# A change to a kernel

A Trainium2 kernel in raw Bass. Each change is traced through the code before it is run; then its result is given, and at the end why.

## The inputs

From the reference program:

~~~python
D_MODEL = 1024
BATCH = 1
SEQ = 256
DEPTH = 1
N_HEADS = 8
HEAD_DIM = 64
ATTN_WIDTH = N_HEADS * HEAD_DIM
MOBA_BLOCK = 256
MOBA_TOPK = 3
MOBA_Q_CHUNK = 64
POOL_WINDOWS = (2, 4, 8, 16)
POOL_GROUPS = len(POOL_WINDOWS)
POOL_WIDTH = D_MODEL // 2
POOL_GROUP_WIDTH = POOL_WIDTH // POOL_GROUPS
N_BRANCHES = 2
IN_WIDTH = 3 * ATTN_WIDTH + POOL_WIDTH + N_BRANCHES * D_MODEL
REL_BUCKETS = 32
REL_MAX_DIST = 128
N_EXPERT_GROUPS = 4
EXPERTS_PER_GROUP = 8
N_EXPERTS = N_EXPERT_GROUPS * EXPERTS_PER_GROUP
EXPERT_TOPK = 2
D_EXPERT = D_MODEL // 2
N_MOD = 6
EPS = 1e-6
NEG_INF = -1e30
DEPTH_2 = 2
HGRN_WIDTH = D_MODEL // 4
HGRN_HEADS = HGRN_WIDTH // HEAD_DIM
HGRN_CHUNK = 64
FOURIER_WIDTH = D_MODEL // 4
FOURIER_GROUPS = FOURIER_WIDTH // HEAD_DIM
ATTN_WIDTH_2 = D_MODEL // 2
ATTN_HEADS = ATTN_WIDTH_2 // HEAD_DIM
MIX_WIDTH = HGRN_WIDTH + FOURIER_WIDTH + ATTN_WIDTH_2
DILATED_PATTERNS = ((128, 1), (512, 4), (2048, 16))
ROPE_THETA = 10000.0
D_FF = 4 * D_MODEL
def setup_inputs(seed=0):
    out = dict(first_inputs(seed))
    for name, value in second_inputs(seed + 1).items():
        if name != "x":
            out[name + "_2"] = value
    return out
def setup_inputs(seed=0):
    import zlib
    import numpy as np
    out = dict(_drawn_inputs(seed))
    spreads = {}
    factors = {'norm1_g': 3.507,
     'b_gate': 8.0,
     'rel_bias': 2.692,
     'b_router_group': 8.0,
     'b_router_expert': 6.841,
     'attn_norm_w_2': 3.903,
     'hgrn_lower_bounds_2': 4.699,
     'final_norm_w_2': 2.698}
    for name, (base, spread) in spreads.items():
        noise = np.random.default_rng([zlib.crc32(name.encode()), seed]).standard_normal(out[name].shape)
        drawn = base * np.exp(spread * noise) if base else spread * noise
        out[name] = jnp.asarray(drawn.astype(out[name].dtype))
    for name, factor in factors.items():
        out[name] = (out[name] * factor).astype(out[name].dtype)
    return out
~~~

## The kernel

This version passes the check below. Parts that the changes do not touch are left out, as marked.

~~~python
import concourse.bass as bass
import concourse.mybir as mybir
import numpy as np
from concourse.alu_op_type import AluOpType as ALU
F32 = mybir.dt.float32
I32 = mybir.dt.int32
ACT = mybir.ActivationFunctionType
AX = mybir.AxisListType
P = 128
D = 1024
S = 256
KC = D // P
ST = S // P
# ... lines 14 to 19 left out
NE = GROUPS * PER_GROUP
SLOTS = 64
CAP = SLOTS
CHUNKS = 2 * S // P
DE = 512
EC = DE // P
# ... lines 26 to 33 left out
TILE = 2048
R = 12
T_ADA, T_IN, T_BRANCH, T_OUT = 24, 16, 4, 4
T_EXPERT = 6
T_LAYER = 12 + 4 + 16 + 16
N_TILES = T_ADA + T_IN + T_BRANCH + T_OUT + NE * T_EXPERT + DEPTH2 * T_LAYER
PRM = {}
# ... lines 41 to 49 left out
for _n, _w in (("ones", P), ("ident", P), ("headones", P), ("sign", 1), ("invf", 1),
# ... lines 51 to 56 left out
def constants():
    c = np.zeros((P, N_CST), np.float32)
    pos, row = np.arange(S), np.arange(P)
    def put(name, a):
        lo, hi = CST[name]
        c[:, lo:hi] = np.asarray(a, np.float64).reshape(P, hi - lo).astype(np.float32)
    put("ident", np.eye(P))
    put("ones", np.ones((P, P)))
    put("headones", (row[:, None] // DH == row[None] // DH))
    put("sign", np.where(row % DH < DH // 2, -1.0, 1.0))
    inv = np.float32(10000.0) ** (-np.arange(0, DH, 2, dtype=np.float32) / np.float32(DH))
    put("invf", inv[row % (DH // 2)])
    put("first4", np.broadcast_to(GROUPS - np.arange(GROUPS), (P, GROUPS)))
    put("first32", np.broadcast_to(NE - np.arange(NE), (P, NE)))
# ... lines 71 to 73 left out
    put("lnmask", ln.reshape(ST, P, S).transpose(1, 0, 2))
# ... lines 75 to 77 left out
    put("dft_c", np.stack(blk, 1) / np.sqrt(DH))
# ... lines 79 to 81 left out
    put("dft_t", dt)
# ... lines 83 to 90 left out
    put("hmask", m)
# ... lines 92 to 97 left out
    put("pool_a", a.reshape(4, ST, P, S).transpose(2, 0, 1, 3))
# ... lines 99 to 116 left out
    t[BUCKETS, ~past] = NEG
    return t
T_EXP = T_ADA + T_IN + T_BRANCH + T_OUT
T_LAYERS = T_EXP + NE * T_EXPERT
PAIRS = NE // 2
RX = 6
RL = 8
UPS = 14
SEVENS = UPS + 15
AHEAD, KEPT = R + RX, R + RX + 1
# ... lines 127 to 136 stand in the diff
AGAIN, FIRST_TILES = first_slots()
def expert_slot(n):
# ... lines 139 to 146 stand in the diff
        n = t % R if t < T_EXP else expert_slot(t - T_EXP) if t < T_LAYERS else (t - T_LAYERS) % RL
# ... lines 148 to 161 stand in the diff
        "ex_in ex_out decay pair_half_0 pair_half_1 far_out at_ready at_sum placed o_square o_scaled hg_ready q_turned k_turned rot_b rot_a rot_ready folded "
        "last_recip last_root h_last score_max score_exp prob_ready hid_ready relu_done first_product sum_ready sum_used diff_ready x_down two_added").split()
class Count:
    def __init__(self, sem):
        self.sem, self.n = sem, 0
    def up(self, ins):
        ins.then_inc(self.sem, 1)
        self.n += 1
        return ins
class Use:
    def __init__(self, n, use, ap):
        self.n, self.use, self.ap = n, use, ap
class G:
    def __init__(self, nc, ctx, dram, out):
# ... lines 176 to 178 left out
        self.slot_filled = [sem(f"slot_filled_{i}") for i in range(R + RX + 2)]
# ... lines 180 to 182 left out
        self.at = {}
# ... lines 184 to 188 left out
        self.ring = [fix(f"ring{i}", TILE) for i in range(R)]
# ... lines 190 to 202 left out
        self.bank = [ctx.enter_context(nc.psum_tensor(f"bank{i}", [P, 512], F32)) for i in range(8)]
# ... lines 204 to 211 left out
    def p(self, name, a=0, n=None):
        lo, hi = PRM[name]
        return self.prm[:, lo + a:(lo + a + n) if n is not None else hi]
    def c(self, name, a=0, n=None):
        lo, hi = CST[name]
        if name == "hmask":
            return self.pool_a[:, a:a + n]
        return self.cst[:, lo + a:(lo + a + n) if n is not None else hi]
    def take(self, e, key, n=None):
        if n is None:
            n = self.cycle[self.turn % len(self.cycle)]
            self.turn += 1
        u = self.at[key] = Use(n, self.fills[n], self.bank[n][:, :])
# ... lines 225 to 228 left out
        if self.fills[n]:
            e.wait_ge(self.bank_free[n], self.fills[n])
    def full(self, e, *key):
        u = self.at[key]
        e.wait_ge(self.bank_full[u.n], u.use + 1)
        return u.ap
    def read(self, key, ins):
        return ins.then_inc(self.bank_free[self.at[key].n], 1)
    def evac(self, e, *key):
        u = self.at[key]
        e.wait_ge(self.bank_free[u.n], u.use + 1)
# ... lines 240 to 246 stand in the diff
            ins.then_inc(self.s["slots_freed"], 1)
            self.owed -= 1
        return ins
    def after(self, e):
        if self.step.n:
            e.wait_ge(self.step.sem, self.step.n)
class Attn:
    def __init__(self, name, number, q, k, v, add, causal, out, pbuf, ptbuf, qk_ready, v_ready, first_score):
        self.name, self.base, self.q, self.k, self.v = name, 16 * number, q, k, v
        self.add, self.causal, self.out, self.pbuf, self.ptbuf = add, causal, out, pbuf, ptbuf
# ... lines 257 to 259 left out
    def pieces(self):
        return [(kt, qt) for kt in range(ST) for qt in range(ST) if not (self.causal and kt > qt)]
def memory(g):
# ... lines 263 to 288 left out
    g.top = mod_off = max(g.top, gate_off + 4 * (D + (RX - 1) * TILE))
# ... lines 290 to 316 left out
    g.a_s = g.area("a_s", EC * 2 * SLOTS)
# ... lines 318 to 323 left out
    g.pick, g.pickw = (g.area(n, ST * 2 * SLOTS) for n in ("pick", "pickw"))
# ... lines 325 to 327 left out
    g.gy = g.area("gy", D)
    g.ring += [g.area(f"ringx{n}", TILE) for n in range(RX - 1)] + [g.pool_a]
    g.ring += [x_all[:, 2 * KC * P:4 * KC * P], g.x_t]
    assert KC * P == D == TILE // 2
# ... lines 332 to 334 left out
    g.put = g.area("put", S)
    g.h_tok = g.h_t[:, :].rearrange("p (s d) -> p s d", s=ST)
    g.iota, g.ready = g.slot_cst[:, P:2 * P], g.slot_cst[:, 2 * P:]
    g.over_act = g.gate[:, 0:1024].rearrange("p (c t) -> p c t", c=EC)
# ... lines 339 to 356 left out
    g.D = [near[:, (4 + 2 * dr) * S:(6 + 2 * dr) * S] for dr in range(2)]
# ... lines 358 to 364 left out
    g.sums = [g.ring[RL + n] for n in range(2)]
    g.cq_turned, g.ck_turned = (g.ring[RL][:, n * 4 * S:(n + 1) * 4 * S].rearrange("p (c t) -> p c t", c=4) for n in range(2))
# ... lines 367 to 369 left out
    rest = [apart(a, n) for a in (g.ring[RL + 2], g.ring[RL + 3], g.m_all[:, KC * S:2 * KC * S]) for n in range(4)]
# ... lines 371 to 396 left out
def layer_tile(l, j):
    return T_LAYERS + l * T_LAYER + j
ADA_TILES = [ada_tile(n) for n in FRONT] + [ada_tile(n) for n in range(8, T_ADA)]
OTHER_TILES = [t for t in range(T_EXP) if t not in ADA_TILES]
def slot_free(sp, g, t):
    old = BEFORE[t]
    if old < 0:
        if t < T_EXP:
            return
        if SLOT[t] == R + 5:
            g.full(sp, "dif", 3)
        elif SLOT[t] == R + 3:
            g.full(sp, "a", "m", 3)
        elif SLOT[t] == R + 2:
            g.full(sp, "pol", 3)
        elif SLOT[t] == R + 4:
            sp.wait_ge(g.s["ada_placed"], 12)
        elif SLOT[t] == KEPT:
            sp.wait_ge(g.s["x_kept"], 16)
            sp.wait_ge(g.s["squares"], SQUARES[1] + KC)
        else:
            sp.wait_ge(g.s["mixed1"], KC)
        return
    if old in ADA_TILES:
        sp.wait_ge(g.s["ada_freed"], ADA_TILES.index(old) + 1)
    elif old < T_EXP:
        sp.wait_ge(g.s["slots_freed"], OTHER_TILES.index(old) + 1)
    elif T_EXP <= old < T_LAYERS:
        n = old - T_EXP
        sp.wait_ge(g.s["col_b" if n % 2 else "col_a"], n // 2 + 1)
    else:
        sp.wait_ge(g.s["slots_freed"], len(OTHER_TILES) + old - T_LAYERS + 1)
def sp_program(sp, g):
    w = g.dram["weights"]
    sp.dma_start(g.x_t[:, :], g.dram["x"]).then_inc(g.s["x_in"], 16)
    for t in [*range(T_EXP), *(T_EXP + n for n in FIRST_TILES)]:
        if SLOT[t] == KEPT:
            sp.wait_ge(g.s["h_scaled"], 2 * KC)
# ... lines 435 to 453 stand in the diff
    sp.wait_ge(g.s["most_known"], 1)
    most = sp.value_load(g.most[0:1, 0:1])
    with sp.If(most > CAP):
        with sp.Fori(0, PAIRS) as i:
            for ex in range(2):
                sp.wait_ge(g.s["over_done"], i * 2 + (ex + 1))
                for n in range(T_EXPERT):
                    t = T_EXP + 4 * (n // 2) + 2 * (n % 2) + ex
                    sp.dma_start(g.ring[n][:, :], w[bass.ds(i * 12 + t, 1)].rearrange("a p f -> (a p) f")).then_inc(g.s["over_filled"], 16)
        sp.wait_ge(g.s["over_done"], NE + 1)
    for t in range(T_LAYERS, N_TILES):
        slot_free(sp, g, t)
        sp.dma_start(g.ring[SLOT[t]][:, :], w[t]).then_inc(g.slot_filled[SLOT[t]], 16)
# ... lines 467 to 474 left out
    last = 0 if n in (4, 6) else 1
    for k in range(last + 1):
        ins = e.matmul(u.ap[:, 0:S], g.c("ones"), sq[:, k, :], start=k == 0, stop=k == last)
# ... lines 478 to 485 left out
        ins = e.matmul(u.ap[:, 0:S], g.c("ones"), g.sq2[:, k, :], start=k == 0, stop=k == KC - 1)
# ... lines 487 to 491 left out
        ins = e.matmul(u.ap[:, n * S:(n + 1) * S], g.c("ones"), sq[:, 0, :], start=True, stop=True)
# ... lines 493 to 495 left out
def pe_chunk(e, g, key, w, j, width, kc, acts, ready, bank=None):
    u = g.take(e, key, bank)
    for k in range(kc):
        ready(k)
        ins = e.matmul(u.ap[:, 0:S], w[:, k * width + j * P:k * width + (j + 1) * P], acts[:, k, :], start=k == 0, stop=k == kc - 1)
# ... lines 501 to 504 left out
    for tt in range(ST):
# ... lines 506 to 519 left out
def pe_turn(e, g, A, c):
    for j in range(2):
        u = g.take(e, (A.name, "t", c, j))
        e.wait_ge(g.s["prob"], A.base + 4 * c + 2 * j + 2)
        for n, (kt, qt) in enumerate(A.pieces()):
            pr = A.pbuf[(4 * c + 2 * j + qt) % 8]
            ins = e.transpose(u.ap[:, n * P:(n + 1) * P], pr[:, kt * P:(kt + 1) * P], g.c("ident"))
        g.last(u, ins)
def pe_mix(e, g, A, c):
# ... lines 529 to 533 left out
    for kt in range(ST):
        for j in range(2):
# ... lines 536 to 538 left out
            if kt == 1 and j == 0:
                ins.then_inc(g.s["mix_half"], 1)
# ... lines 541 to 548 left out
def pe_ada_rows(e, g, i):
    w = g.filled(e, ada_tile(FRONT[i]))
# ... lines 551 to 559 left out
def pe_ada_pair(e, g, m, bank=None):
    u = g.take(e, ("ada", m), 6 if m < 4 else bank)
# ... lines 562 to 567 left out
    stat, acc = (g.select, g.acc_pair[0]) if m < 4 else (g.c("ones", 0, 32), g.acc_pair[m % 2])
    for q in range(4):
        ins = e.matmul(u.ap[32 * q:32 * q + 32, 0:P].rearrange("p (n t i) -> p n t i", n=2, t=2), stat, acc[:, :, :, q, :], start=True, stop=True)
# ... lines 571 to 575 left out
def ada_turned(e, g, m):
# ... lines 577 to 580 left out
    return g.at["ada", m].ap
def pe_unread(e, g, n):
    e.wait_ge(g.s["ones_set"], 1)
    twice = g.c("ones").unsqueeze(1).to_broadcast([P, 2, P])
    for i in range(n):
        e.matmul(g.bank[5][:, 0:S].rearrange("p (n t) -> p n t", n=2), g.c("ones"), twice, start=True, stop=True)
def pe_first(e, g, A):
# ... lines 588 to 590 left out
    def part(j, ks, jjs=(0, 1)):
        w = g.filled(e, in_tile(j))
# ... lines 593 to 615 left out
    part(0, (0, 1))
# ... lines 617 to 619 left out
    part(1, (0, 1))
    part(0, (2, 3))
    rows(4)
    part(1, (2, 3))
    rows(5)
    sums(2)
    part(2, (0, 1, 2, 3))
    rows(6)
    part(0, (4, 5))
    rows(7)
    part(1, (4, 5), (0,))
    sums(3)
    part(1, (4, 5), (1,))
    part(2, (4, 5))
    for j in range(3):
        part(j, (6, 7))
    g.cycle, g.turn = range(8), 6
    ready = lambda k: h_ready(e, g, 0, k)
    part(3, range(KC))
# ... lines 639 to 641 left out
    for j in range(4):
        w = g.filled(e, in_tile(4 + j))
# ... lines 644 to 650 left out
    for j in range(8):
        w = g.filled(e, in_tile(8 + j))
# ... lines 653 to 662 left out
        for tt in range(ST):
# ... lines 664 to 674 left out
    for j in range(2):
        w = g.filled(e, branch_tile(j))
# ... lines 677 to 679 left out
    for j in range(2):
        w = g.filled(e, branch_tile(2 + j))
# ... lines 682 to 686 left out
    for j in range(4):
        w = g.filled(e, branch_tile(4 + j))
# ... lines 689 to 695 left out
def pe_logits(e, g, k):
    e.wait_ge(g.s["h_scaled"], KC + k + 1)
    for tt in range(ST):
        u = g.take(e, ("z", tt), 4 + tt) if k == 0 else g.at["z", tt]
        ins = e.matmul(u.ap[:, 0:36], g.xs[:, k, tt * P:(tt + 1) * P], g.p("w_router", k * 36, 36), start=k == 0, stop=k == KC - 1)
# ... lines 701 to 704 left out
def pe_turn_tokens(e, g, n, bank):
    u = g.take(e, ("h_tok", n), bank)
    for j in range(4):
        k, tt = 4 * (n % 2) + j, n // 2
        e.wait_ge(g.s["h_scaled"], KC + k + 1)
        ins = e.transpose(u.ap[:, j * P:(j + 1) * P], g.xs[:, k, tt * P:(tt + 1) * P], g.c("ident"))
# ... lines 711 to 716 left out
        ins = e.matmul(u.ap[:, 0:512].rearrange("p (n t) -> p n t", n=4), g.c("ones"), four, start=True, stop=True)
# ... lines 718 to 725 left out
    for tt in range(ST):
        ins = e.matmul(u.ap[:, tt:tt + 1], g.sq[:, 0, tt * P:(tt + 1) * P], g.c("ones", 0, 1), start=tt == 0, stop=True, skip_group_check=True)
# ... lines 728 to 742 left out
    u = g.take(e, ("count",), 3)
    for n, (a, b) in enumerate(((g.before_0, g.before_1), (g.through_0, g.through_1))):
        e.matmul(u.ap[:, n * NE:(n + 1) * NE], ones, a, start=True, stop=False)
        ins = e.matmul(u.ap[:, n * NE:(n + 1) * NE], ones, b, start=False, stop=True)
    g.last(u, ins)
def pe_gather(e, g, bank):
    for k in range(KC):
        for tt in range(ST):
            ins = e.matmul(g.bank[bank + k // 4][:, (k % 4) * P:(k % 4 + 1) * P], g.h_tok[:, tt, k * P:(k + 1) * P],
# ... lines 752 to 771 stand in the diff
            ins.then_inc(g.s["last_scattered"], 1)
def pe_experts(e, g):
    s = g.s
    assert g.owed == 0
    for n in range(4, 8):
        g.idle(e, n)
    for n in range(2):
        g.idle(e, n)
    e.wait_ge(s["pick_ready"], 1)
    pe_gather(e, g, 0)
    for n in range(2, 4):
        g.idle(e, n)
    for p in range(PAIRS):
        tile, b = T_EXP + 12 * p, 2 * (p % 2)
        x = lambda half: lambda m, ex: g.x_s[:, 4 * half + m, ex * SLOTS:(ex + 1) * SLOTS]
        a = lambda m, ex: g.a_s[:, m * P + ex * SLOTS:m * P + (ex + 1) * SLOTS]
        if p:
            e.wait_ge(s["x_placed"], 2 * p + 4)
        for half in range(2):
            if p == 0:
                e.wait_ge(s["x_placed"], 2 * half + 2)
            pe_columns(e, g, tile + 2 * half, b, 4, x(half), half == 0, half == 1)
        if p:
            pe_scatter(e, g, p - 1, 0)
# ... lines 796 to 806 stand in the diff
        ins.then_inc(s["put_turned"], 1)
        e.wait_ge(s["a_copied"], p + 1)
        pe_columns(e, g, tile + 8, b, EC, a, True, True)
        if p < CHUNKS - 1:
            e.wait_ge(s["pick_ready"], p + 2)
            pe_gather(e, g, 2 - b)
# ... lines 813 to 819 stand in the diff
    g.over_from = e.bass.cur_bb
    e.br_cond(most > CAP, "pe_over_all", "pe_layers")
    e.bass.switch_bb("pe_layers")
def pe_over_all(e, g):
    s = g.s
    e.wait_ge(s["last_scattered"], 4)
    e.sem_inc(s["over_done"], 1)
    for n in range(4):
        for j in range(4):
            k, tt = 2 * n + j // 2, j % 2
            ins = e.transpose(g.bank[n][:, j * P:(j + 1) * P], g.h_tok[:, tt, k * P:(k + 1) * P], g.c("ident"))
        ins.then_inc(s["over_ready"], 1)
    e.wait_ge(s["over_h"], KC)
    with e.Fori(0, NE) as i:
        e.wait_ge(s["over_diag"], i * 2 + 2)
        for tt in range(ST):
            ins = e.matmul(g.bank[0][:, tt * P:(tt + 1) * P], g.c("ones"), g.over_dg[:, tt * P:(tt + 1) * P], start=True, stop=True)
# ... lines 837 to 839 left out
        for fc in range(EC):
            if fc >= 2:
                e.wait_ge(s["over_a"], i * 4 + (fc - 1))
            for which in range(2):
                b = g.bank[(fc % 2) * 2 + which]
                for k in range(KC):
                    c = (k % 4) * 512 + fc * P
                    ins = e.matmul(b[:, 0:S], g.ring[2 * which + k // 4][:, c:c + P], g.h[:, k, :], start=k == 0, stop=k == KC - 1)
                ins.then_inc(s["over_up" if which else "over_gate"], 1)
        e.wait_ge(s["over_a"], i * 4 + 4)
        for oc in range(KC):
            for k in range(EC):
                c = k * 512 + (oc % 4) * P
                ins = e.matmul(g.bank[4 + oc // 2][:, (oc % 2) * S:(oc % 2 + 1) * S], g.ring[4 + oc // 4][:, c:c + P], g.over_act[:, k, :],
# ... lines 854 to 856 left out
def pe_layer(e, g, l):
# ... lines 858 to 861 left out
    def project(tile, oc):
        w = g.filled(e, layer_tile(l, tile))
# ... lines 864 to 866 left out
    def tokens(tile, j):
        w = g.filled(e, layer_tile(l, tile))
        pe_tokens(e, g, ("av", l, j), w, g.h, ready)
        g.owed += 1
    for tile in range(2):
        w = g.filled(e, layer_tile(l, tile))
# ... lines 873 to 884 left out
    w = g.filled(e, layer_tile(l, 6))
# ... lines 886 to 901 left out
        ins = e.matmul(u.ap[:, c * S:(c + 1) * S], g.c("headones"), g.tmp4[:, c, :], start=True, stop=True)
# ... lines 903 to 905 left out
    for c in range(2):
# ... lines 907 to 909 left out
        for part in range(2):
            ins = e.matmul(u.ap[:, 0:S], g.V[:, c, part * P:(part + 1) * P], g.c("dft_t", part * S, S), start=part == 0, stop=part == 1)
# ... lines 912 to 930 left out
    for j in range(4):
        w = g.filled(e, layer_tile(l, 12 + j))
# ... lines 933 to 941 left out
    for j in range(2):
        w = g.filled(e, layer_tile(l, 16 + j))
# ... lines 944 to 951 left out
    w = g.filled(e, layer_tile(l, 18 + SEVENS))
# ... lines 953 to 966 left out
def pe_seven(e, g, l, i):
    key, b, of = seven_block(l, i)
    w = g.filled(e, layer_tile(l, 18 + i))
# ... lines 970 to 978 left out
    x, y = (g.at[(*key, n)] for n in range(2))
    e.wait_ge(g.s["diff_ready"], 5 * l + (1 if i < UPS else b + 2))
    def product(u, at, a, act, first):
        for k in range(4):
            ins = e.matmul(u.ap[:, at * P:(at + 1) * P], a[:, k, :], act[:, k, :], start=k == 0 and (of == 1 or (b == 0 and first)),
# ... lines 984 to 993 left out
    ins = product(x, 1, a12, b21, False)
    if b == of - 1:
        g.last(x, ins)
    ins = product(y, 3, a22, t4, False)
# ... lines 998 to 1000 left out
def pe_hgrn(e, g, l, dr, c):
# ... lines 1002 to 1018 left out
    for tt in range(ST):
        us = [g.take(e, ("lv", l, dr, c, tt, j)) for j in range(2)]
        for lv in range(NM):
            for j in range(2):
                lo = DH * j
                for b in range(2):
                    t = slice(tt * P + HB * b, tt * P + HB * b + HB)
# ... lines 1026 to 1032 left out
def pe_hgrn_out(e, g, l):
# ... lines 1034 to 1039 left out
    for c in range(2):
        u = g.take(e, ("o", l, c))
        for tt in range(ST):
            for far in range(2):
                for j in range(2):
                    lo, hd = DH * j, 2 * c + j
                    v = slice(hd * DH, (hd + 1) * DH)
# ... lines 1047 to 1052 left out
                    if tt == far == 1 and j == 0:
                        ins.then_inc(g.s["o_half"], 1)
# ... lines 1055 to 1073 left out
def pe_layer_turn(e, g, l, c):
    for j in range(2):
# ... lines 1076 to 1078 left out
        for kt in range(ST):
            for qt in range(ST):
                ins = e.transpose(u.ap[:, (2 * kt + qt) * P:(2 * kt + qt + 1) * P], g.prob[h % 4][:, qt * S + kt * P:qt * S + (kt + 1) * P],
                                  g.c("ident"))
        g.last(u, ins)
def pe_layer_mix(e, g, l, c):
# ... lines 1085 to 1088 left out
    for kt in range(ST):
        for j in range(2):
# ... lines 1091 to 1093 left out
            if kt == 1 and j == 0:
                ins.then_inc(g.s["mix_half"], 1)
    g.last(u, ins)
def pe_out_first(e, g, l, out):
    j = len(out)
    w = g.filled(e, layer_tile(l, 12 + j))
# ... lines 1100 to 1131 left out
def act_attention_step(e, g, A, c):
# ... lines 1133 to 1137 left out
    if 1 <= c <= 4:
        for j in range(2):
            w = len(A.pieces()) * P
# ... lines 1141 to 1143 left out
            g.read((A.name, "t", c - 1, j), e.copy(A.ptbuf[(2 * (c - 1) + j) % 4][:, 0:w], ps[:, 0:w]))
    if 2 <= c <= 5:
        ps = g.full(e, A.name, "m", c - 2)
        e.wait_ge(g.s["mix_half"], A.base // 4 + c - 1)
        g.read((A.name, "m", c - 2), e.copy(A.out[:, c - 2, :], ps[:, 0:S]))
def act_ada_rows(e, g, i):
# ... lines 1150 to 1153 left out
    g.read(("rows", i), e.copy(g.acc[i % 2], ps[:, 0:256]))
def act_first(e, g, A):
# ... lines 1156 to 1158 left out
    first = PRM["b_gate"][0]
    e.dma_start(g.prm[:, 0:first], g.dram["prm"][:, 0:first]).then_inc(s["prm_in"], 16)
# ... lines 1161 to 1180 left out
    e.dma_start(g.prm[:, first:], g.dram["prm"][:, first:]).then_inc(s["prm_late"], 16)
    e.dma_start(g.pool_a[:, :], g.dram["cst"][:, a0:a1]).then_inc(s["pool_in"], 16)
    for oc in range(8):
        ps = g.full(e, "qk", oc)
        g.read(("qk", oc), e.copy((g.q3 if oc < 4 else g.k3)[:, oc % 4, :], ps[:, 0:S]))
# ... lines 1186 to 1196 left out
        for oc in (2 * j, 2 * j + 1):
# ... lines 1198 to 1200 left out
    for gr in range(4):
        ps = g.full(e, "dif", gr)
        g.read(("dif", gr), e.copy(g.pbuf[gr], ps[:, 0:S]))
# ... lines 1204 to 1212 left out
def act_place(e, g, p):
    s = g.s
    to = {ex: g.x_s[:, :, ex * SLOTS:(ex + 1) * SLOTS] for ex in range(2)}
    if p == 0:
        e.wait_ge(s["starts_ready"], 1)
        first = e.value_load(g.start_i[0:1, 1:2], min_val=0, max_val=P * gathered_by(0) - SLOTS)
        for h in range(2):
            four = slice(4 * h, 4 * h + 4)
            e.wait_ge(s["x_dve"], h + 1)
            e.copy(to[1][:, four, :], g.x_all[:, four, bass.ds(first, SLOTS)]).then_inc(s["x_placed"], 1)
            e.copy(to[0][:, four, :], g.x_all[:, four, 0:SLOTS]).then_inc(s["x_placed"], 1)
        return
    for ex in range(2):
        first = e.value_load(g.start_i[0:1, 2 * p + ex:2 * p + ex + 1], min_val=0, max_val=P * gathered_by(p) - SLOTS)
        if p < CHUNKS:
            e.wait_ge(s["x_dve"], 2 * p + 2)
        for c in ("col_a", "col_b"):
            e.wait_ge(s[c], 6 * p - 2)
        e.copy(to[ex], g.x_all[:, :, bass.ds(first, SLOTS)]).then_inc(s["x_placed"], 1)
def act_experts(e, g):
    s = g.s
    act_place(e, g, 0)
    for p in range(PAIRS):
        b = 2 * (p % 2)
        for n in ("col_a", "col_b"):
            e.wait_ge(s[n], 6 * p + 2)
# ... lines 1239 to 1250 stand in the diff
def act_over(e, g):
    s = g.s
    e.wait_ge(s["most_known"], 1)
    most = e.value_load(g.most[0:1, 0:1])
    with e.If(most > CAP):
        for n in range(4):
            e.wait_ge(s["over_ready"], 4)
            for k in (2 * n, 2 * n + 1):
                e.activation(g.h[:, k, :], g.bank[n][:, (k % 2) * S:(k % 2 + 1) * S], ACT.Identity, bias=g.mod[:, 24 + k:25 + k]).then_inc(s["over_h"], 1)
        with e.Fori(0, NE) as i:
            e.wait_ge(s["over_cb"], i + 1)
            e.copy(g.over_cbs, g.bank[0][:, 0:S]).then_inc(s["over_cbs"], 1)
            for fc in range(EC):
                e.wait_ge(s["over_gate"], i * 4 + (fc + 1))
                e.activation(g.over_act[:, fc, :], g.bank[(fc % 2) * 2][:, 0:S], ACT.Silu).then_inc(s["over_silu"], 1)
def act_layer(e, g, l):
# ... lines 1267 to 1277 left out
    def evict(oc):
# ... lines 1279 to 1283 left out
        elif oc < 10:
            if l == 0 and oc == 8:
                e.wait_ge(s["x_out"], KC)
            g.read(("in", l, oc), e.copy(g.uT[:, oc - 8, :], ps))
        else:
            g.read(("in", l, oc), e.copy((g.cq if oc < 14 else g.ck)[:, (oc - 10) % 4, :], ps))
    def tokens(j):
        for tt in range(ST):
            ps = g.full(e, "av", l, j, tt)[:, 0:256]
            dst = g.av[:, tt, :] if j == 0 else g.cv[:, tt, (j - 1) * 256:j * 256]
            g.read(("av", l, j, tt), e.copy(dst, ps))
# ... lines 1295 to 1305 left out
    for oc in range(10, 14):
# ... lines 1307 to 1314 left out
    for oc in (2, 3):
# ... lines 1316 to 1321 left out
    D = g.D[1].rearrange("p (h s x) -> p h s x", h=4, s=ST)
    for b in range(2):
        rows = slice(HB * b, HB * b + HB)
        e.copy(AT[rows, :, :, b, :], D[rows]).then_inc(s["placed"], 1)
    tokens(1)
    o, inv = g.sg[:, 0:2, :], g.sg[:, 2:4, :]
    for c in range(2):
        ps = g.full(e, "o", l, c)[:, 0:S]
        e.wait_ge(g.s["o_half"], 2 * l + c + 1)
        g.read(("o", l, c), e.copy(o[:, c, :], ps))
        g.evac(e, "o", l, c)
        e.activation(g.tmp4[:, c, :], o[:, c, :], ACT.Square).then_inc(s["o_square"], 1)
    for c in range(2):
        ps = g.full(e, "V", l, c)[:, 0:S]
        e.wait_ge(s["ex_in"], 32 * (l + 1))
        g.read(("V", l, c), e.copy(g.V[:, c, :], ps))
# ... lines 1338 to 1341 left out
    for c in range(2):
        ps = g.full(e, "four", l, c)[:, 0:S]
        e.wait_ge(s["decay"], 32 * (l + 1))
        g.read(("four", l, c), e.copy(g.mix[:, 2 + c, :], ps))
# ... lines 1346 to 1360 left out
    for i in range(UPS):
        two = g.hid[:, 4 + 2 * i:6 + 2 * i, :]
        act_first_product(e, g, ("up7", l, i))
        g.evac(e, "up7", l, i, 1)
        e.activation(two, two, ACT.Relu).then_inc(s["relu_done"], 1)
        e.wait_ge(s["relu_done"], UPS * l + i + 1)
        e.activation(two, two, ACT.Square).then_inc(s["hid_ready"], 1)
def act_first_product(e, g, key):
    x = g.full(e, *key, 0)
    e.copy(g.one_a, x[:, 0:P]).then_inc(g.s["first_product"], 1)
# ... lines 1371 to 1384 left out
        to = q ^ 1
# ... lines 1386 to 1393 left out
def act_layer_turn(e, g, l, c):
    for h in (2 * c, 2 * c + 1):
        ps = g.full(e, "t", l, h)
        if h >= 4:
            g.full(e, "m", l, c - 2)
            e.wait_ge(g.s["mix_half"], 4 * (l + 1) + c - 1)
        g.read(("t", l, h), e.copy(g.prob_t[h % 4], ps))
def act_layer_mix(e, g, l, c):
    ps = g.full(e, "m", l, c)
    e.wait_ge(g.s["mix_half"], 4 * (l + 1) + c + 1)
    g.read(("m", l, c), e.copy(g.mix[:, 4 + c, :], ps[:, 0:S]))
# ... lines 1405 to 1409 left out
def act_far(e, g, l, dr):
    AT = g.AT.rearrange("p (c j) (s b x) -> p j c s b x", j=2, s=ST, b=2)
    rows = slice(HB * dr, HB * dr + HB)
    for j in range(2):
        ps = g.full(e, "far", l, dr, j)
        e.copy(g.AL[:, (4 * dr + 2 * j) * P:(4 * dr + 2 * j + 2) * P], ps[:, 0:2 * P]).then_inc(g.s["far_out"], 1)
        g.read(("far", l, dr, j), e.copy(AT[rows, j, :, :, 1 - dr, :], ps[rows, S:2 * S].rearrange("p (c s x) -> p c s x", c=2, s=ST)))
def act_program(e, g):
# ... lines 1418 to 1422 left out
        tt = n // 2
# ... lines 1424 to 1436 left out
    for tt in range(ST):
        t = slice(tt * P, (tt + 1) * P)
        e.wait_ge(g.s["last_recip"], tt + 1)
        e.activation(g.rs2[:, t], g.scr2[:, t], ACT.Sqrt).then_inc(g.s["last_root"], 1)
    for tt in range(ST):
# ... lines 1442 to 1445 left out
    ins = e.tensor_scalar(scr, ps, 1.0 / n, EPS, ALU.mult, ALU.add)
# ... lines 1447 to 1449 left out
def dve_norm(e, g, n, scale, h, rs, scr):
    ps = g.full(e, "ss", n)
    dve_inv(e, g, ("ss", n), ps[:, 0:S], scr, D, None, "recip")
# ... lines 1453 to 1492 left out
        ins = e.scalar_tensor_tensor(out=o, in0=w[:, k * 256:(k + 1) * 256], scalar=g.cact[:, k:k + 1], in1=o, op0=ALU.mult, op1=ALU.add)
# ... lines 1494 to 1496 left out
def dve_ada_bias(e, g, m):
# ... lines 1498 to 1502 left out
    first = g.column.rearrange("p (n t i) -> p n t i", n=2, t=2)[:, :, :, 0]
    e.tensor_tensor(four(g.mod), first, four(g.p("b_ada")), ALU.add).then_inc(g.s["ada_placed"], 1)
def dve_first(e, g, A):
# ... lines 1506 to 1514 left out
    for m in range(4):
        dve_ada_bias(e, g, m)
        e.wait_ge(s["ada_placed"], m + 1)
        two = slice(2 * m, 2 * m + 2)
# ... lines 1519 to 1534 left out
        for tt in range(ST):
# ... lines 1536 to 1555 left out
    for oc in range(KC):
# ... lines 1557 to 1564 left out
    for oc in range(KC):
# ... lines 1566 to 1575 left out
    for oc in range(KC):
        if oc in (0, 2):
# ... lines 1578 to 1591 left out
    g.read(("ss", 1), e.tensor_scalar(g.rms, ps[:, 0:ST], 1.0 / D, EPS, ALU.mult, ALU.add))
# ... lines 1593 to 1648 left out
def dve_route(e, g):
# ... lines 1650 to 1654 left out
    stat = [g.rt_m[:, n * ST:(n + 1) * ST] for n in range(16)]
    m, total, e1, pg, fi, df, w1, w2 = stat[0:8]
    tops = stat[8:10]
    fis = stat[10:12]
# ... lines 1659 to 1662 left out
    for tt in range(ST):
# ... lines 1664 to 1667 left out
    for tt in range(ST):
# ... lines 1669 to 1701 left out
    ins = e.scalar_tensor_tensor(out=g.place, in0=ps[:, 0:2 * NE].rearrange("p (s e) -> p s e", s=ST), scalar=1.0 - 2 * P,
                                 in1=v3(rt["picked"]), op0=ALU.add, op1=ALU.mult)
# ... lines 1704 to 1731 left out
def dve_chunk_picks(e, g, c):
    at = g.ends
    if c:
        g.step.up(e.tensor_scalar(g.ends_c, g.ends, float(P * c), None, ALU.subtract))
        g.after(e)
        at = g.ends_c
    for tt in range(ST):
        o = g.pick[:, tt * P:(tt + 1) * P]
        g.step.up(e.tensor_scalar(o, g.iota, at[:, tt:tt + 1], None, ALU.is_equal))
    for tt in range(ST):
        o = g.pick[:, tt * P:(tt + 1) * P]
        g.after(e)
        ins = e.scalar_tensor_tensor(out=o, in0=g.iota, scalar=at[:, ST + tt:ST + tt + 1], in1=o, op0=ALU.is_equal, op1=ALU.add)
    ins.then_inc(g.s["pick_ready"], 1)
def dve_weights_picked(e, g, p):
    for tt in range(ST):
        for j in range(2):
            o, ex = g.pickw[:, (2 * tt + j) * SLOTS:(2 * tt + j + 1) * SLOTS], 2 * p + j
            ins = e.tensor_scalar(o, g.iota[:, 0:SLOTS], g.rank[:, tt, ex:ex + 1], g.comb[:, tt, ex:ex + 1], ALU.is_equal, ALU.mult)
    ins.then_inc(g.s["pickw_ready"], 1)
def dve_chunk_in(e, g, c, bank):
    for half in range(2):
        e.wait_ge(g.s["gathered"], 2 * c + half + 1)
        e.tensor_tensor(g.x_all[:, 4 * half:4 * half + 4, c * P:(c + 1) * P],
                        g.bank[bank + half][:, :].rearrange("p (k t) -> p k t", k=4),
                        g.mod[:, 24 + 4 * half:28 + 4 * half].unsqueeze(2).to_broadcast([P, 4, P]), ALU.add).then_inc(g.s["x_dve"], 1)
def dve_experts(e, g):
    s = g.s
    dve_chunk_in(e, g, 0, 0)
    dve_chunk_picks(e, g, 1)
    for p in range(PAIRS):
        b = 2 * (p % 2)
        if p:
            e.wait_ge(s["put_turned"], p)
        dve_weights_picked(e, g, p)
# ... lines 1767 to 1773 stand in the diff
            dve_chunk_picks(e, g, p + 2)
        for n in ("col_a", "col_b"):
            e.wait_ge(s[n], 6 * p + 6)
        e.tensor_copy(g.gy[:, 512:1024], g.bank[b + 1][:, :]).then_inc(s["gy_dve"], 1)
def dve_over(e, g):
    s = g.s
    most = e.value_load(g.most[0:1, 0:1])
    with e.If(most > CAP):
        e.wait_ge(s["over_h"], KC)
        with e.Fori(0, NE) as i:
            e.wait_ge(s["over_done"], i + 1)
            for tt in range(ST):
                e.tensor_scalar(g.over_dg[:, tt * P:(tt + 1) * P], g.c("ident"), g.over[:, tt, bass.ds(i, 1)], None,
                                ALU.mult).then_inc(s["over_diag"], 1)
            e.wait_ge(s["over_cbs"], i + 1)
            for fc in range(EC):
# ... lines 1790 to 1792 left out
                e.tensor_tensor(a, a, g.bank[(fc % 2) * 2 + 1][:, 0:S], ALU.mult).then_inc(s["over_mul"], 1)
# ... lines 1794 to 1813 left out
def dve_norm_two(e, g):
    ps = g.full(e, "ss", 2)
    g.step.up(e.tensor_scalar(g.inv1, ps[:, 0:S], 1.0 / D, EPS, ALU.mult, ALU.add))
# ... lines 1817 to 1819 left out
    ins = e.scalar_tensor_tensor(out=g.inv12, in0=ps[:, S:2 * S], scalar=1.0 / D, in1=g.inv1, op0=ALU.mult, op1=ALU.mult)
# ... lines 1821 to 1827 left out
def dve_add_squares(e, g, n, j, per, sq=None):
# ... lines 1829 to 1831 left out
    sq = g.sq2 if sq is None else sq
    to = sq[:, 0:per, :]
    ins = e.tensor_tensor(to, to, sq[:, j * per:(j + 1) * per, :], ALU.add)
# ... lines 1835 to 1838 left out
def dve_layer(e, g, l):
# ... lines 1840 to 1866 left out
    for c in range(4):
        rev = slice(None, None, -1) if c >= 2 else slice(None)
# ... lines 1869 to 1879 left out
    e.tensor_tensor(g.D[1], g.D[0], g.D[1], ALU.add).then_inc(s["at_sum"], 1)
# ... lines 1881 to 1924 left out
    for oc in range(4):
        ps = g.full(e, "up", l, oc)
        g.read(("up", l, oc), e.tensor_tensor(g.hid[:, oc, :], ps[:, 0:S], g.rs2, ALU.mult))
    for oc in range(4):
        g.evac(e, "up", l, oc)
        ins = e.scalar_tensor_tensor(out=g.hid[:, oc, :], in0=g.hid[:, oc, :], scalar=0.0, in1=g.hid[:, oc, :], op0=ALU.max,
                               op1=ALU.mult)
    step.up(ins)
    chunks_done = step.n
    last, w1 = (g.p("gf2"), 0) if l else (g.prm, PRM["layer"][0] + 16)
    dve_weight_sums(e, g, l, 1)
    for i in range(SEVENS):
# ... lines 1937 to 1939 left out
        elif b == of - 1:
# ... lines 1941 to 1943 left out
            two = g.x[:, 2 * mp:2 * mp + 2, :].rearrange("p c t -> p (c t)")
            ins = e.tensor_tensor(two, two, g.pair_c, ALU.add)
# ... lines 1946 to 1975 left out
def dve_weight_sums(e, g, l, i):
    w = g.filled(e, layer_tile(l, 18 + i))
# ... lines 1978 to 1982 left out
    first = g.step.n
    g.step.up(e.tensor_tensor(s3, a11, a21, ALU.subtract))
    e.wait_ge(g.step.sem, first)
# ... lines 1986 to 1999 left out
def dve_seven(e, g, key, n, out):
    two = lambda a: a.rearrange("p (n t) -> p n t", n=2)
# ... lines 2002 to 2029 left out
        ins = e.tensor_scalar(pr, pr, total[:, qt:qt + 1], None, ALU.mult)
# ... lines 2031 to 2037 left out
def halves(a, hh):
# ... lines 2039 to 2089 left out
        for tt in range(ST):
# ... lines 2091 to 2101 left out
def dve_last(e, g):
    s = g.s
    ps = g.full(e, "ss", 6)
    for tt in range(ST):
        t = slice(tt * P, (tt + 1) * P)
        g.step.up(e.tensor_scalar(g.scr2[:, t], ps[:, t], 1.0 / D, EPS, ALU.mult, ALU.add))
    for tt in range(ST):
# ... lines 2109 to 2111 left out
    for tt in range(ST):
        t = slice(tt * P, (tt + 1) * P)
        e.wait_ge(s["last_root"], tt + 1)
        half = g.h_t[:, tt * KC * P:(tt + 1) * KC * P].rearrange("p (k t) -> p k t", k=KC)
        e.tensor_tensor(half, g.xw[:, :, t], g.rs2[:, t].unsqueeze(1).to_broadcast([P, KC, P]), ALU.mult).then_inc(s["h_last"], 1)
def dve_program(e, g):
# ... lines 2118 to 2122 left out
    e.wait_ge(g.s["x_kept"], 32)
# ... lines 2124 to 2182 left out
def kernel(**inputs):
# ... lines 2184 to 2193 left out
    first = np.empty((T_EXP, P, TILE), np.float32)
    for place, parts in ((ada_tile, cols(a["w_ada"][0], 256)), (in_tile, cols(w_in, 256)), (branch_tile, branch)):
        for n, part in enumerate(parts):
# ... lines 2197 to 2201 left out
    ex = np.stack([wg, wu, wd], 1).reshape(NE // 2, 2, 3, 2, P, TILE).transpose(0, 2, 3, 1, 4, 5).reshape(-1, P, TILE)
    tiles.append(ex)
    for l in range(DEPTH2):
        w = a["w_in_2"][l]
        W = 256
        part = lambda lo, n: w[:, lo:lo + n]
# ... lines 2208 to 2215 left out
    def put(name, v):
# ... lines 2217 to 2237 left out
    dram = {k: nc.dram_tensor("in_" + k, v.shape, mybir.dt.from_np(v.dtype), kind="ExternalInput").ap() for k, v in arrays.items()}
    dram["row"] = nc.dram_tensor("bias_rows", (HEADS, NB_ROW), F32, kind="Internal").ap()
    dram["x_kept"] = nc.dram_tensor("x_kept", (P, KC * S), F32, kind="Internal").ap()
# ... lines 2241 to 2246 left out
~~~

## The check

Each version is built for the chip and then run in the instruction-level simulator with its race detector on. The run must end, and the outputs must be finite and agree with the reference within bounds. A version can fail by a data race, a semaphore race, a deadlock, NaN or inf, wrong values, a read of memory that it has not written, or a refusal by the build. The simulator fills memory that was never written with NaN and refuses most reads of bytes that still belong to an earlier tile.

## Change 1, to the kernel above

~~~diff
--- before.py
+++ after.py
@@ -127,10 +127,11 @@
 FIRST_SLOTS = (R + 5, R + 3, R + 2, 0, 1, 2, 3, 4, 5, AHEAD, R, R + 1, 6, 7, 8, 9, 10, R + 4, 11, KEPT)
 ONCE = {19: AHEAD}
 EARLY = len(FIRST_SLOTS)
-BY_HALVES = range(EARLY, 38)
+LAST_HALVES = {PAIRS * 12 - 6: "last_up", PAIRS * 12 - 2: "last_down"}
 def first_slots():
     rest = [n for n in range(EARLY) if n not in ONCE]
     again = [slot for slot in FIRST_SLOTS if slot not in ONCE.values()]
+    again.insert(8, again.pop(again.index(KEPT)))
     tile_of = {slot: n for n, slot in ONCE.items()}
     tile_of.update(zip(again, rest))
     return again, [tile_of[slot] for slot in FIRST_SLOTS]
@@ -139,8 +140,6 @@
     if n < EARLY:
         return FIRST_SLOTS[FIRST_TILES.index(n)]
     return AGAIN[(n - EARLY) % len(AGAIN)]
-def pieces(t):
-    return 2 if t - T_EXP in BY_HALVES else 1
 def slots():
     slot, use, before, last, uses = [], [], [], {}, {}
     for t in range(N_TILES):
@@ -148,14 +147,14 @@
         slot.append(n)
         use.append(uses.get(n, 0))
         before.append(last.get(n, -1))
-        uses[n], last[n] = use[-1] + pieces(t), t
+        uses[n], last[n] = use[-1] + 1, t
     return slot, use, before
 SLOT, USE, BEFORE = slots()
 SEMS = ("x_in prm_in prm_late ones_set none_set cst_in late_in tab_in pos_in pool_in row_out bias_in mask_in slots_in result_out slots_freed ada_freed "
         "cact_ready cact_spread ada_rows ada_turned ada_placed select_ready squares sq_added recip root h_scaled h_shifted trig_ready rope_ready lb_diff lb_exp "
         "dve_step shift_routed rms_ready route_exp_in route_exp_out picked summed x_placed starts_ready most_known x_moe xw x_out "
         "row_max row_exp prob mixed1 "
-        "mix_half o_half col_a col_b half_used x_kept pick_ready pickw_ready gathered x_dve gy_act gy_dve "
+        "mix_half o_half col_a col_b x_kept last_up last_down pick_ready pickw_ready gathered x_dve gy_act gy_dve "
         "silu_done act_ready act_turned a_copied put_turned put_ready last_scattered "
         "over_ready over_filled over_diag over_cb over_cbs over_gate over_up over_silu over_mul over_a over_done over_h "
         "sig_ready forget log_in log_f keys cum_ready "
@@ -240,7 +239,7 @@
     def last(self, u, ins):
         return ins.then_inc(self.bank_full[u.n], 1)
     def filled(self, e, t):
-        e.wait_ge(self.slot_filled[SLOT[t]], 16 * (USE[t] + pieces(t)))
+        e.wait_ge(self.slot_filled[SLOT[t]], 16 * (USE[t] + 1))
         return self.ring[SLOT[t]]
     def hand_back(self, ins):
         if self.owed:
@@ -435,19 +434,15 @@
             sp.dma_start(g.dram["x_kept"], g.x_t[:, :]).then_inc(g.s["x_kept"], 16)
         slot_free(sp, g, t)
         sp.dma_start(g.ring[SLOT[t]][:, :], w[t]).then_inc(g.slot_filled[SLOT[t]], 16)
-    for n in BY_HALVES[::2]:
-        for h in range(2):
-            for ex in range(2):
-                t = T_EXP + n + ex
-                if h:
-                    slot_free(sp, g, t)
-                else:
-                    sp.wait_ge(g.s["half_used"], 2 * ((BEFORE[t] - T_EXP) // 2 + 1))
-                part = slice(h * D, (h + 1) * D)
-                sp.dma_start(g.ring[SLOT[t]][:, part], w[t][:, part]).then_inc(g.slot_filled[SLOT[t]], 16)
-    for t in range(T_EXP + BY_HALVES[-1] + 1, T_LAYERS):
-        slot_free(sp, g, t)
-        sp.dma_start(g.ring[SLOT[t]][:, :], w[t]).then_inc(g.slot_filled[SLOT[t]], 16)
+    for n in range(EARLY, PAIRS * 12, 2):
+        halved = LAST_HALVES.get(n)
+        first = slice(0, D if halved else TILE)
+        for t in (T_EXP + n, T_EXP + n + 1):
+            slot_free(sp, g, t)
+            sp.dma_start(g.ring[SLOT[t]][:, first], w[t][:, first]).then_inc(g.slot_filled[SLOT[t]], 16)
+        if halved:
+            for t in (T_EXP + n, T_EXP + n + 1):
+                sp.dma_start(g.ring[SLOT[t]][:, D:], w[t][:, D:]).then_inc(g.s[halved], 16)
     n = max(t for t in range(T_EXP, T_LAYERS) if SLOT[t] == KEPT) - T_EXP
     sp.wait_ge(g.s["col_b" if n % 2 else "col_a"], n // 2 + 1)
     sp.dma_start(g.x_t[:, :], g.dram["x_kept"]).then_inc(g.s["x_kept"], 16)
@@ -752,20 +747,21 @@
                            g.pick[:, tt * P:(tt + 1) * P], start=tt == 0, stop=tt == 1)
         if k % 4 == 3:
             ins.then_inc(g.s["gathered"], 1)
-def pe_columns(e, g, tile, bank, blocks, stat, first, last):
+def pe_columns(e, g, tile, bank, blocks, stat, first, last, at=None):
+    halved = LAST_HALVES.get(tile - T_EXP)
     pair = [g.filled(e, tile + ex) for ex in range(2)]
-    for m in range(blocks):
+    for m in at or range(blocks):
+        if halved and m == 2:
+            e.wait_ge(g.s[halved], 32)
         for ex in range(2):
             ins = e.matmul(g.bank[bank][ex * SLOTS:(ex + 1) * SLOTS, :], stat(m, ex),
                            pair[ex][:, m * 512:(m + 1) * 512], start=first and m == 0, stop=last and m == blocks - 1)
-            if m == 1:
-                ins.then_inc(g.s["half_used"], 1)
             if m == blocks - 1:
                 ins.then_inc(g.s["col_b" if ex else "col_a"], 1)
-def pe_scatter(e, g, p, half):
+def pe_scatter(e, g, p, half, at=range(4)):
     gy, put = g.gy, g.put
     e.wait_ge(g.s["gy_dve" if half else "gy_act"], p + 1)
-    for oc in range(4 * half, 4 * half + 4):
+    for oc in range(4 * half + at[0], 4 * half + at[-1] + 1):
         ins = e.matmul(g.bank[4 + oc // 2][:, (oc % 2) * S:(oc % 2 + 1) * S], gy[:, oc * P:(oc + 1) * P], put[:, :],
                        start=p == oc % 2 == 0, stop=False, skip_group_check=True)
         if p == PAIRS - 1 and oc % 2 == 1:
@@ -796,11 +792,15 @@
         for half in range(2):
             pe_columns(e, g, tile + 4 + 2 * half, b + 1, 4, x(half), half == 0, half == 1)
         if p:
-            pe_scatter(e, g, p - 1, 1)
+            pe_scatter(e, g, p - 1, 1, (0, 1))
+        if p == PAIRS - 1:
+            break
         e.wait_ge(s["act_ready"], p + 1)
         for f in range(EC):
             ins = e.transpose(g.bank[b][:, f * P:(f + 1) * P], g.act[:, f * P:(f + 1) * P], g.c("ident"))
         ins.then_inc(s["act_turned"], 1)
+        if p:
+            pe_scatter(e, g, p - 1, 1, (2, 3))
         e.wait_ge(s["pickw_ready"], p + 1)
         for tt in range(ST):
             ins = e.transpose(g.bank[b + 1][:, tt * P:(tt + 1) * P], g.pickw[:, tt * P:(tt + 1) * P], g.c("ident"))
@@ -813,7 +813,25 @@
         e.wait_ge(s["put_ready"], p + 1)
         pe_columns(e, g, tile + 10, b + 1, EC, a, True, True)
     for half in range(2):
-        pe_scatter(e, g, PAIRS - 1, half)
+        e.wait_ge(s["act_ready"], PAIRS + half)
+        for f in range(2 * half, 2 * half + 2):
+            ins = e.transpose(g.bank[b + 1 if half else 2 - b][:, f * P:(f + 1) * P], g.act[:, f * P:(f + 1) * P], g.c("ident"))
+        ins.then_inc(s["act_turned"], 1)
+        if not half:
+            pe_scatter(e, g, PAIRS - 2, 1, (2, 3))
+    e.wait_ge(s["pickw_ready"], PAIRS)
+    for tt in range(ST):
+        ins = e.transpose(g.bank[3 - b][:, tt * P:(tt + 1) * P], g.pickw[:, tt * P:(tt + 1) * P], g.c("ident"))
+    ins.then_inc(s["put_turned"], 1)
+    for half in range(2):
+        e.wait_ge(s["a_copied"], PAIRS + half)
+        pe_columns(e, g, tile + 8, b, EC, a, True, True, (2 * half, 2 * half + 1))
+    pe_columns(e, g, tile + 10, b + 1, EC, a, True, True, (0, 1))
+    e.wait_ge(s["put_ready"], PAIRS)
+    pe_scatter(e, g, PAIRS - 1, 0, (0, 1))
+    pe_columns(e, g, tile + 10, b + 1, EC, a, True, True, (2, 3))
+    pe_scatter(e, g, PAIRS - 1, 0, (2, 3))
+    pe_scatter(e, g, PAIRS - 1, 1)
 def pe_over(e, g):
     e.wait_ge(g.s["most_known"], 1)
     most = e.value_load(g.most[0:1, 0:1])
@@ -1239,12 +1257,19 @@
         if p:
             e.wait_ge(s["act_turned"], p)
         e.activation(g.act[:, :], g.bank[b][:, :], ACT.Silu).then_inc(s["silu_done"], 1)
-        e.wait_ge(s["act_turned"], p + 1)
-        e.copy(g.a_s[:, :], g.bank[b][:, :]).then_inc(s["a_copied"], 1)
-        e.wait_ge(s["put_turned"], p + 1)
-        e.copy(g.put[:, :], g.bank[b + 1][:, 0:S]).then_inc(s["put_ready"], 1)
         if p < PAIRS - 1:
+            e.wait_ge(s["act_turned"], p + 1)
+            e.copy(g.a_s[:, :], g.bank[b][:, :]).then_inc(s["a_copied"], 1)
+            e.wait_ge(s["put_turned"], p + 1)
+            e.copy(g.put[:, :], g.bank[b + 1][:, 0:S]).then_inc(s["put_ready"], 1)
             act_place(e, g, p + 1)
+        else:
+            for half in range(2):
+                two = slice(half * 256, half * 256 + 256)
+                e.wait_ge(s["act_turned"], p + half + 1)
+                e.copy(g.a_s[:, two], g.bank[b + 1 if half else 2 - b][:, two]).then_inc(s["a_copied"], 1)
+            e.wait_ge(s["put_turned"], p + 1)
+            e.copy(g.put[:, :], g.bank[3 - b][:, 0:S]).then_inc(s["put_ready"], 1)
         for n in ("col_a", "col_b"):
             e.wait_ge(s[n], 6 * p + 5)
         e.copy(g.gy[:, 0:512], g.bank[b][:, :]).then_inc(s["gy_act"], 1)
@@ -1767,7 +1792,8 @@
         for n in ("col_a", "col_b"):
             e.wait_ge(s[n], 6 * p + 4)
         e.wait_ge(s["silu_done"], p + 1)
-        e.tensor_tensor(g.act[:, :], g.act[:, :], g.bank[b + 1][:, :], ALU.mult).then_inc(s["act_ready"], 1)
+        for two in (slice(0, 512),) if p < PAIRS - 1 else (slice(0, 256), slice(256, 512)):
+            e.tensor_tensor(g.act[:, two], g.act[:, two], g.bank[b + 1][:, two], ALU.mult).then_inc(s["act_ready"], 1)
         if p < CHUNKS - 1:
             dve_chunk_in(e, g, p + 1, 2 - b)
         if p < CHUNKS - 2:
~~~

### Trace

**Step 1. The hunks.**
- `BY_HALVES` goes and `LAST_HALVES` names tiles 186 (`last_up`) and 190 (`last_down`). KEPT moves to index 8 of `again`.
- `pieces(t)` goes; `slots()` and `filled` count one fill of 16 per tile.
- `SEMS` loses `half_used` and gains `last_up` and `last_down`.
- SP loads tiles 20..191 in pairs, whole, with the second halves of 186/187 and 190/191 on the new semaphores.
- `pe_columns` gains `at` and a wait before m=2; `pe_scatter` gains `at`.
- `pe_experts` splits scatter half 1, leaves the loop early at p=15, and runs a tail on banks 0..3.
- ACT's and DVE's last trips work in halves on `a_s` and `act`.

**Step 2. Slot map.** R=12, RX=6, AHEAD=18, KEPT=19. `again` was [17,15,14,0,1,2,3,4,5,12,13,6,7,8,9,10,16,11,19]. Now it is [17,15,14,0,1,2,3,4,19,5,12,13,6,7,8,9,10,16,11]. `rest` is tiles 0..18, so both have 19 entries. `FIRST_TILES` becomes [0..7, 9, 19, 10..18, 8]. Every one of the 20 first tiles has its own slot. Tile 19 stays in slot 18 and no later tile goes there, since AGAIN lacks 18.

**Step 3. Does tile 8 in KEPT block p=0?** SP reaches it last. It waits for `h_scaled` 16, `x_kept` 16 and `squares`. These are norm and copy events ahead of routing, and the h_tok transposes themselves wait on `h_scaled`. None needs an expert matmul, so the load is late at worst.

**Step 4. Reload waits.** For n=20..38 the old tile is n-20; from 39 on it is n-19. Tile 20 waits `col_a>=1`; tile 39 (slot 17, old 20) waits `col_a>=11`; tile 191 (slot 17, old 172) waits `col_a>=87`. A wait for tile m needs only loads up to m+1, already issued. No cycle. PE's fill waits are 16*(USE+1), and each tile now adds exactly 16 to its slot semaphore, halved tiles included.

**Step 5. Halved tiles.** `slot_free` covers the whole slot before the first half, and SP issues the second half afterwards. The second halves of the two tiles share one semaphore, whose total is 32, and PE waits for 32 before m=2. Sharing is harmless because the full total is awaited and nothing else increments it. Tile 186 is `tile + 4 + 2*1` at tile 180, and 190 is `tile + 10`; the lookups match. For 190, `at=(0,1)` never reads columns 1024 and up; `(2,3)` waits first.

**Step 6. Reload of x_t.** The last KEPT tile was 190. It is now 28+19*8=180, so SP waits `col_a>=91`. `col_a` is 90 after p=14 and 91 after tile 180's last matmul. Tile 180 is the ex=0 tile, so `col_a` is the right one, and DVE still waits for `x_kept` 32.

**Step 7. Layer tiles.** The last occupants of slots 0..7 are 175..179, 181, 184, 185. `slot_free` derives its waits from BEFORE, so earlier loads remain ordered. The over branch reloads `ring[0..5]` only after `over_done`, which PE raises after `last_scattered` 4. Slot 17 still ends with tile 191; the line that reloads `hmask` is left out.

**Step 8. Middle trip, p=5 (b=2).** Scatter (4, half 1) does oc 4,5 on bank 6, then the act transposes go to bank 2, then oc 6,7 go to bank 7. Could ACT overwrite `put` before oc 6,7 read it? ACT waits `put_turned` 6, attached to a PE transpose issued later; the Trainium skill's TensorE page states that matmuls complete in program order. `gy[512:]` is rewritten only after col 36, later still. At p=1 and p=2, the gather into banks 2-b and 3-b follows the `gy_dve` wait in the (0,1) part.

**Step 9. Last trip, banks.** p=15, b=2, so 2-b=0 and 3-b=1. Bank 0 last held p=14's first down half: PE waited `gy_act>=15` in scatter (14,0). Bank 1 held the other half: PE waited `gy_dve>=15` in scatter (14,1,(0,1)). Half 0's transposes after `act_ready` 16 write bank 0 while DVE may still read bank 3 for its second multiply: different banks. Half 1 waits `act_ready` 17, when DVE has left bank 3, then writes bank 3 columns 256..511.

**Step 10. ACT side.** `act_turned` stood at 15; ACT waits 16 then 17. It copies bank 0 columns 0..255, then bank 3 columns 256..511, matching PE's f=0,1 and 2,3. `a_copied` reaches 16, 17 and PE waits those. `a(m, ex)` for m=0,1 reads `a_s` columns 0..255, disjoint from the copy still running. Old readers of `a_s` precede `act_turned` 16 on PE. Bank 2 is written by tile 188 after SiLU has left it, closed by `silu_done` 16 through `act_ready`. Bank 3 is written by tile 190 after `a_copied` 17.

**Step 11. put and the tail.** `pickw_ready` 16 needs `put_turned` 15 only. PE turns into bank 1 and raises 16; ACT copies from bank 1. Scatter (14,1,(2,3)) was issued before that increment, so `put` is free. Then ACT waits cols 95, which the (2,3) call of tile 188 raises before any wait of PE on `gy_act`. Only m=3 increments, so `at` adds no extra counts: 95 and 96. `gy_act` 16 lets oc 0..3 go; the (2,3) part of tile 190 gives 96; `gy_dve` 16 lets oc 4..7 go. No cycle.

**Step 12. Accumulation.** Does a scatter between the halves of tile 190 clear its bits? Scatter uses banks 4 and 5, the open group bank 3, and `first_mm` clears one bank only. Starts fall at m=0 and stops at m=3, once per half of the partitions. `last_scattered` gets four increments, oc 1,3,5,7.

**Step 13. Names and room.** The printed list holds 120 names, one more than before, plus 20 slot and 16 bank semaphores. No buffer is added. Remaining uses of `pieces` or `BY_HALVES` in left-out lines cannot be seen. Transposes write fp32 to PSUM as before, and DVE's halves keep one PSUM input each.

**Step 14. Weighing.** The riskiest new access is the half-1 transpose into bank 3 beside DVE's product; `e.wait_ge(s["act_ready"], PAIRS + half)` at 17 closes it. The next is `put` under the postponed scatter, closed by `put_turned`. No fault was found in the printed lines, so the forecast is a pass.

Verdict before the run: it passes the check (chance of passing: 86 in 100).

### Result

The version passed the check. It also gave the right result on a Trainium2 chip.

## Why change 1 passed

A near version failed with a semaphore race:

~~~text
SemaphoreRace: PE (I-2741) waits for semaphore $226 slot_filled_7 >= 240, which can be met by SP (I-12209) (incremented it to 240) and also by SP (I-12212) (incremented it to 256): on hardware the wait may pass after either.
~~~

From that version to this one (the hunks that bear on the fault; 6 others are left out):

~~~diff
--- before.py
+++ after.py
@@ -128,9 +128,9 @@
 ONCE = {19: AHEAD}
 EARLY = len(FIRST_SLOTS)
-BY_HALVES = range(EARLY, 38)
-LAST_HALVES = range((PAIRS - 1) * 12 + 4, PAIRS * 12)
+LAST_HALVES = {PAIRS * 12 - 6: "last_up", PAIRS * 12 - 2: "last_down"}
 def first_slots():
     rest = [n for n in range(EARLY) if n not in ONCE]
     again = [slot for slot in FIRST_SLOTS if slot not in ONCE.values()]
+    again.insert(8, again.pop(again.index(KEPT)))
     tile_of = {slot: n for n, slot in ONCE.items()}
     tile_of.update(zip(again, rest))
@@ -157,5 +155,5 @@
         "dve_step shift_routed rms_ready route_exp_in route_exp_out picked summed x_placed starts_ready most_known x_moe xw x_out "
         "row_max row_exp prob mixed1 "
-        "mix_half o_half col_a col_b half_used x_kept pick_ready pickw_ready gathered x_dve gy_act gy_dve "
+        "mix_half o_half col_a col_b x_kept last_up last_down pick_ready pickw_ready gathered x_dve gy_act gy_dve "
         "silu_done act_ready act_turned a_copied put_turned put_ready last_scattered "
         "over_ready over_filled over_diag over_cb over_cbs over_gate over_up over_silu over_mul over_a over_done over_h "
@@ -241,6 +239,6 @@
     def last(self, u, ins):
         return ins.then_inc(self.bank_full[u.n], 1)
-    def filled(self, e, t, part=None):
-        e.wait_ge(self.slot_filled[SLOT[t]], 16 * (USE[t] + (pieces(t) if part is None else part + 1)))
+    def filled(self, e, t):
+        e.wait_ge(self.slot_filled[SLOT[t]], 16 * (USE[t] + 1))
         return self.ring[SLOT[t]]
     def hand_back(self, ins):
@@ -437,25 +435,13 @@
         slot_free(sp, g, t)
         sp.dma_start(g.ring[SLOT[t]][:, :], w[t]).then_inc(g.slot_filled[SLOT[t]], 16)
-    for n in BY_HALVES[::2]:
-        for h in range(2):
-            for ex in range(2):
-                t = T_EXP + n + ex
-                if h:
-                    slot_free(sp, g, t)
-                else:
-                    sp.wait_ge(g.s["half_used"], 2 * ((BEFORE[t] - T_EXP) // 2 + 1))
-                part = slice(h * D, (h + 1) * D)
-                sp.dma_start(g.ring[SLOT[t]][:, part], w[t][:, part]).then_inc(g.slot_filled[SLOT[t]], 16)
-    for t in range(T_EXP + BY_HALVES[-1] + 1, T_EXP + LAST_HALVES[0]):
-        slot_free(sp, g, t)
-        sp.dma_start(g.ring[SLOT[t]][:, :], w[t]).then_inc(g.slot_filled[SLOT[t]], 16)
-    for n in LAST_HALVES[::2]:
-        for h in range(2):
-            for ex in range(2):
-                t = T_EXP + n + ex
-                if h == 0:
-                    slot_free(sp, g, t)
-                part = slice(h * D, (h + 1) * D)
-                sp.dma_start(g.ring[SLOT[t]][:, part], w[t][:, part]).then_inc(g.slot_filled[SLOT[t]], 16)
+    for n in range(EARLY, PAIRS * 12, 2):
+        halved = LAST_HALVES.get(n)
+        first = slice(0, D if halved else TILE)
+        for t in (T_EXP + n, T_EXP + n + 1):
+            slot_free(sp, g, t)
+            sp.dma_start(g.ring[SLOT[t]][:, first], w[t][:, first]).then_inc(g.slot_filled[SLOT[t]], 16)
+        if halved:
+            for t in (T_EXP + n, T_EXP + n + 1):
+                sp.dma_start(g.ring[SLOT[t]][:, D:], w[t][:, D:]).then_inc(g.s[halved], 16)
     n = max(t for t in range(T_EXP, T_LAYERS) if SLOT[t] == KEPT) - T_EXP
     sp.wait_ge(g.s["col_b" if n % 2 else "col_a"], n // 2 + 1)
@@ -763,18 +749,12 @@
             ins.then_inc(g.s["gathered"], 1)
 def pe_columns(e, g, tile, bank, blocks, stat, first, last, at=None):
-    halves = tile - T_EXP in LAST_HALVES
-    if not halves:
-        for ex in range(2):
-            g.filled(e, tile + ex)
-    pair = [g.ring[SLOT[tile + ex]] for ex in range(2)]
+    halved = LAST_HALVES.get(tile - T_EXP)
+    pair = [g.filled(e, tile + ex) for ex in range(2)]
     for m in at or range(blocks):
-        if halves and m % 2 == 0:
-            for ex in range(2):
-                g.filled(e, tile + ex, m // 2)
+        if halved and m == 2:
+            e.wait_ge(g.s[halved], 32)
         for ex in range(2):
             ins = e.matmul(g.bank[bank][ex * SLOTS:(ex + 1) * SLOTS, :], stat(m, ex),
                            pair[ex][:, m * 512:(m + 1) * 512], start=first and m == 0, stop=last and m == blocks - 1)
-            if m == 1:
-                ins.then_inc(g.s["half_used"], 1)
             if m == blocks - 1:
                 ins.then_inc(g.s["col_b" if ex else "col_a"], 1)
~~~

The place most likely to break is the split load of tiles 186/187 and 190/191: PE wants the first half early. SP sends the second halves without waiting for the first ones to land. This holds because the first half counts on `slot_filled`, one 16 per tile, while the second counts on `g.s[halved]`, awaited at its full 32 before m=2.

The near version put both halves on the slot's semaphore, and `filled(e, tile + ex, m // 2)` waited after the first. With its slot order, slot 7 holds tile 184 last: four uses before the experts, one first tile, two pieces for tile 32, seven for 51..165, so USE is 14. The first half raises the count to 240, the second to 256, matching the message, and PE waits for 240. This identification is recounted from the code, since the message names the instructions only by their ids.

The deciding rule is in the message and in the Trainium skill's DMA page: two DMAs in flight on one semaphore can mix their engine increments, so an intermediate total does not show which one landed. The kernel before the change also put two halves on one semaphore, but PE waited only for the total of both.

The trace in hindsight. The forecast was right. Step 5 decided it, with step 4's count of exactly 16 per tile: second halves have their own semaphore and the full 32 is awaited. Step 12 is false in "Scatter uses banks 4 and 5, the open group bank 3": between the two parts of tile 190 only oc 0 and 1 run, so only bank 4 is touched; bank 5 comes after the group closes. Its conclusion stands. Steps 7 and 13 rested partly on left-out lines (the `hmask` reload, other uses of `pieces`, the bank semaphores). The pass settles the build doubt of step 13 and shows no fault from the `hmask` reload in the simulator; the correct chip result agrees.

To carry over. When a DMA load is split so that a consumer can start on the first part, check that each part awaited separately has its own semaphore, or that the next part is issued only after that wait or after the earlier part's full increment has been awaited; otherwise parts sharing a semaphore are safe only when their full total is awaited.
